# A change to a kernel

A Trainium2 kernel in raw Bass. Each change is traced through the code before it is run; then its result is given, and at the end why.

## The inputs

From the reference program:

~~~python
D_MODEL = 1024
BATCH = 1
SEQ = 1024
DEPTH = 1
N_MIXERS = 4
EPS = 1e-6
SB_HEADS = 16
SB_HEAD_DIM = D_MODEL // SB_HEADS
SB_WIDTH = SB_HEADS * SB_HEAD_DIM
SB_BLOCK = 128
HG_HEAD_DIM = 128
HG_WIDTH = D_MODEL
HG_HEADS = HG_WIDTH // HG_HEAD_DIM
HG_CHUNK = 64
M2_WIDTH = 2 * D_MODEL
M2_HEAD_DIM = 64
M2_HEADS = M2_WIDTH // M2_HEAD_DIM
M2_GROUPS = 8
M2_STATE = 128
M2_CONV = 4
M2_CHUNK = 128
M2_CONV_DIM = M2_WIDTH + 2 * M2_GROUPS * M2_STATE
M2_IN = M2_WIDTH + M2_CONV_DIM + M2_HEADS
RET_HEADS = 4
RET_QK_DIM = D_MODEL // RET_HEADS
RET_V_WIDTH = 2 * D_MODEL
RET_V_DIM = RET_V_WIDTH // RET_HEADS
RET_CHUNK = 128
RET_ROT_BASE = 10000.0
RET_IN = 2 * D_MODEL + 2 * RET_V_WIDTH
kernel_name = "hybrid_interleaved_sb_hgrn2_ssd_retention"
F32 = jnp.float32
_drawn_inputs = setup_inputs
def setup_inputs(seed: int = 0) -> dict:
    key = jax.random.key(seed)
    ks = jax.random.split(key, 24)
    nA, nB, nC, nD = (_layers_of(m) for m in range(N_MIXERS))
    def w(k, shape, fan_in):
        return jax.random.normal(k, shape, F32) * (fan_in ** -0.5)
    def gain(k, shape):
        return 1.0 + 0.02 * jax.random.normal(k, shape, F32)
    dt0 = jnp.exp(jax.random.uniform(ks[12], (nC, M2_HEADS), F32, math.log(1e-3), math.log(1e-1)))
    return {
        "x": jax.random.normal(ks[0], (BATCH, SEQ, D_MODEL), F32),
        "norm_g": gain(ks[1], (DEPTH, D_MODEL)),
        "sb_w_in": w(ks[2], (nA, D_MODEL, 4 * SB_WIDTH), D_MODEL),
        "sb_w_out": w(ks[3], (nA, SB_WIDTH, D_MODEL), SB_WIDTH),
        "hg_w_in": w(ks[4], (nB, D_MODEL, 4 * HG_WIDTH), D_MODEL),
        "hg_lb_logits": 0.5 * jax.random.normal(ks[5], (DEPTH, HG_WIDTH), F32),
        "hg_norm_g": gain(ks[6], (nB, HG_WIDTH)),
        "hg_w_out": w(ks[7], (nB, HG_WIDTH, D_MODEL), HG_WIDTH),
        "m2_w_in": w(ks[8], (nC, D_MODEL, M2_IN), D_MODEL),
        "m2_conv_w": w(ks[9], (nC, M2_CONV, M2_CONV_DIM), M2_CONV),
        "m2_conv_b": 0.02 * jax.random.normal(ks[10], (nC, M2_CONV_DIM), F32),
        "m2_dt_bias": dt0 + jnp.log(-jnp.expm1(-dt0)),
        "m2_a_log": jnp.log(jax.random.uniform(ks[13], (nC, M2_HEADS), F32, 1.0, 16.0)),
        "m2_d": gain(ks[14], (nC, M2_HEADS)),
        "m2_norm_g": gain(ks[15], (nC, M2_WIDTH)),
        "m2_w_out": w(ks[16], (nC, M2_WIDTH, D_MODEL), M2_WIDTH),
        "ret_w_in": w(ks[17], (nD, D_MODEL, RET_IN), D_MODEL),
        "ret_w_out": w(ks[18], (nD, RET_V_WIDTH, D_MODEL), RET_V_WIDTH),
        "final_g": gain(ks[19], (D_MODEL,)),
    }
def setup_inputs(seed=0):
    import zlib
    import numpy as np
    out = dict(_drawn_inputs(seed))
    spreads = {}
    factors = {'norm_g': 4.656, 'final_g': 2.838}
    for name, (base, spread) in spreads.items():
        noise = np.random.default_rng([zlib.crc32(name.encode()), seed]).standard_normal(out[name].shape)
        drawn = base * np.exp(spread * noise) if base else spread * noise
        out[name] = __import__('jax').numpy.asarray(drawn.astype(out[name].dtype))
    for name, factor in factors.items():
        out[name] = (out[name] * factor).astype(out[name].dtype)
    return out
~~~

## The kernel

This version passes the check below. Parts that the changes do not touch are left out, as marked.

~~~python
from contextlib import ExitStack
import concourse.bass as bass
from concourse import mybir
ALU = mybir.AluOpType
ACT = mybir.ActivationFunctionType
F32 = mybir.dt.float32
F32R = mybir.dt.float32r
U8 = mybir.dt.uint8
P = 128
D = 1024
S = 1024
HEADS = 16
HD = D // HEADS
PAIRS = HEADS // 2
KB = D // P
HALF = 512
GQ = HALF // P
SLOTS = 16
EPS = 1e-6
SCALE = HD ** -0.5
UNITS0 = 3
# ... lines 22 to 29 left out
        blocks = (2 * (s % 4), 2 * (s % 4) + 1) if grp else (s % 4,)
# ... lines 31 to 48 left out
def is_first(p):
    return isinstance(p, int) and p == 0
def wait(eng, sem, value):
    if not isinstance(value, int) or value > 0:
        eng.wait_ge(sem, value)
# ... lines 54 to 71 left out
def evac_at(p, s):
    if s % 2 or is_tail(p) or (is_first(p) and s == 0):
        return None
    number = 2 * UNITS0 + 8 * p + s // 2 - 1
    if s == 0:
        return "g", 1, number
    if is_last(p):
        return ("g", s // 4 - 1, 2 * UNITS0 + 8 * p + s // 4 - 1) if s in (4, 8) else None
    return kind_of(p, s - 1), ((s - 1) % 4) // 2, number
def gate_at(p, s):
    evac = evac_at(p, s)
# ... lines 83 to 92 stand in the diff
EARLY = [(n, b) for n in [*range(PARTIAL_TILES), *ORDER[:BANKS]] for b in range(PAIRS - 1)]
EARLY_BY_SLOT = {(PAIRS - 1, s): n for s, n in zip(range(8, 16), (2, 2, 2, 1, 4, 3, 3, 3))}
EARLY_BY_SLOT |= {(PAIRS, s): 4 for s in range(5)}
X_COUNT = [sum(ORDER[m] >= PARTIAL_TILES for m in range(at % 4, at + 1, 4)) for at in range(2 * KB)]
# ... lines 97 to 102 left out
def stick_breaking_layer(nc, x, norm_g, w_in, w_out, final_g, out):
    o_hi_dram = nc.dram_tensor("o_hi_scratch", [PAIRS, P, S], F32).ap()
    o_lo_dram = nc.dram_tensor("o_lo_scratch", [PAIRS, P, S], F32).ap()
    with ExitStack() as ctx:
# ... lines 107 to 112 left out
        hT = sb("hT", [P, 2, KB, S], F32R)
        arena = sb("arena", [P, 2, 4, 2 * S], F32R)
        w_raw = sb("w_raw", [P, 2, HALF])
        a_g = [sb("a_group0", [P, GQ, HALF]), sb("a_group1", [P, GQ, S])]
# ... lines 117 to 123 left out
        ident = sb("ident", [P, P])
        restart = sb("restart", [P, S], U8)
        g_col = sb("g_col", [P, KB])
        ssq = sb("ssq", [P, 2 * KB])
        rstd = sb("rstd", [P, KB])
        mean_sq = sb("mean_sq", [P, KB])
        newton = sb("newton", [P, KB])
        eps_col = sb("eps_col", [P, 1])
        with nc.sbuf_tensor("w_split", [P, 2, 2, KB, P], F32R) as w_split:
            pass
        wo_raw = sb("wo_raw", [P, WO_RING, HALF])
# ... lines 135 to 140 stand in the diff
            return arena[:, par, 2 if swapped else 1, hh * S:(hh + 1) * S]
        def v_of(par):
            return arena[:, par, 3, :].rearrange("p (b x d) -> p b x d", b=KB, x=4)
        def w_out_of(half, hl):
            return arena[:, half, 2 * hl:2 * hl + 2, :].rearrange("p a (b n) -> p (a b) n", n=HALF)
        z_ps = [ps(f"z_ps{b}", [P, S]) for b in range(2)]
        t_ps = [ps(f"t_ps{b}", [P, HALF]) for b in range(2)]
        proj_ps = ps("proj_ps", [P, HALF])
        o_ps = ps("o_ps", [P, HALF])
        z_banks = [z[:, c:c + HALF] for z in z_ps for c in (0, HALF)]
        y_banks = [proj_ps] + z_banks
# ... lines 152 to 155 left out
        x_squared = sem("x_squared")
        mean_ready = sem("mean_ready")
        root_ready = sem("root_ready")
        rstd_ready = sem("rstd_ready")
        x_scaled = sem("x_scaled")
        x_scaled_act = sem("x_scaled_act")
        xt_done = sem("xt_done")
        xt_hi = sem("xt_hi")
        xt_lo = sem("xt_lo")
        w_loaded = [sem(f"w_loaded{b}") for b in range(2)]
        w_hi = sem("w_hi")
        w_ready = sem("w_ready")
        proj_done = sem("proj_done")
        stage_ready = sem("stage_ready")
        qk_hi = sem("qk_hi")
        qk_split = sem("qk_split")
# ... lines 172 to 179 left out
        t_done = sem("t_done")
# ... lines 181 to 189 left out
        o_loaded = [[sem(f"o_loaded{half}_{b}") for b in range(PAIRS - 1)] for half in range(2)]
# ... lines 191 to 208 left out
        x_squared_dve = sem("x_squared_dve")
# ... lines 210 to 222 left out
        def split_of(p, half):
            if is_tail(p):
                cols = slice(half * HALF, (half + 1) * HALF)
                return hT[:, 0, PAIRS - 1, cols], hT[:, 1, PAIRS - 1, cols]
            return o_split[:, 0, :], o_split[:, 1, :]
        def load_x_block(eng, b):
            eng.dma_start(x_blocks[b], x[b * P:(b + 1) * P, :]).then_inc(x_loaded[b], 16)
# ... lines 230 to 241 left out
        def _(sp):
            wo_v = w_out.rearrange("(b p) n -> b p n", p=P)
            def load_w(n, half, buf, columns):
                wait(sp, w_ready, n - 1)
# ... lines 246 to 265 stand in the diff
            swap_k(0, 0)
            def slot(p, par, s):
                if s % 4 < 2 and not (isinstance(p, int) and p >= PAIRS - 1):
                    m = s // 4
                    columns = p + (2 * KB + 1, 1, 3 * KB, KB + 2)[m]
                    load_w(2 * (UNITS0 + 1 + m) + 8 * p + s % 4, s % 4, s % 4, columns)
                if s in (3, 7) and not is_first(p) and not is_tail(p):
                    half = s // 4
                    sp.wait_ge(o_lo, 2 * p - 1 + half)
                    for dram, hl in ((o_hi_dram, 0), (o_lo_dram, 1)):
                        sp.dma_start(dram[bass.ds(p - 1, 1), :, half * HALF:(half + 1) * HALF]
                                     .rearrange("a p n -> (a p) n"),
                                     o_split[:, hl, :].bitcast(F32)).then_inc(o_stored, 16)
# ... lines 279 to 282 left out
            with sp.Fori(0, (PAIRS - 4) // 2) as two:
# ... lines 284 to 293 left out
            def load_wo(n):
                if n == 0:
                    sp.wait_ge(proj_done, 2 * UNITS0 + 8 * (PAIRS - 1))
                wait(sp, wo_ready, n - WO_RING + 1)
                sp.dma_start(wo_raw[:, n % WO_RING, :], wo_v[n % KB, :, (n // KB) * HALF:(n // KB + 1) * HALF]
                             ).then_inc(wo_loaded[n % WO_RING], 16)
            def load_o(half, b):
                cols = slice(half * HALF, (half + 1) * HALF)
                for dram, hl in ((o_hi_dram, 0), (o_lo_dram, 1)):
                    sp.dma_start(hT[:, hl, b, cols].bitcast(F32), dram[b, :, cols]).then_inc(o_loaded[half][b], 16)
# ... lines 304 to 306 left out
            sp.wait_ge(proj_done, 2 * UNITS0 + 8 * (PAIRS - 1) + 1)
            sp.wait_ge(o_stored, 64 * (PAIRS - 2))
# ... lines 309 to 319 left out
            sp.wait_ge(o_stored, 64 * (PAIRS - 1))
            load_o(0, PAIRS - 2)
            for n in range(PARTIAL_TILES):
                sp.wait_ge(gate_ready, 2 * PAIRS - 1 + n)
                sp.dma_start(stage[:, n, :], x[n * P:(n + 1) * P, 0:HALF]).then_inc(xs_loaded[n], 16)
            sp.wait_ge(proj_done, 2 * UNITS0 + 8 * (PAIRS - 1) + 2)
            for b in range(PAIRS - 1):
                load_o(1, b)
            def load_x(n):
                wait(sp, y_sum, n - 3)
                if n == 0:
                    sp.wait_ge(t_done, t_base(PAIRS))
# ... lines 332 to 338 left out
            sp.wait_ge(a_ready, SLOTS * PAIRS)
# ... lines 340 to 347 left out
            sp.wait_ge(out_ready, KB)
            sp.dma_start(out[S - P:S, HALF:S], out_of(KB - 1)[1]).then_inc(stored[(KB - 1) % 2], 16)
        @block.tensor
        def _(pe):
            def project(ring, bank, half, b):
                for n, (wl, hl) in enumerate(((0, 0), (0, 1), (1, 0))):
                    mm = nc.tensor.matmul(bank[:, :], w_split[:, ring, wl, b, :],
                                          hT[:, hl, b, half * HALF:(half + 1) * HALF],
                                          start=(b == 0 and n == 0), stop=(b == KB - 1 and n == 2))
                return mm
            def transpose_v(t_index, t_bank, half_index, buf):
                pe.wait_ge(stage_ready, half_index + 1)
                wait(pe, t_lo, t_index - 1)
                for b in range(GQ):
# ... lines 362 to 396 stand in the diff
                at = ORDER.index(n)
                partial = n < PARTIAL_TILES and b < PAIRS - 1
                last = PAIRS - 2 if partial else KB - 1
                first = PAIRS - 1 if n < PARTIAL_TILES and not partial else 0
                if n == 0 and partial or n == ORDER[0] and b == KB - 1 or n == KB:
                    pe.wait_ge(wo_ready, n // KB * KB + b + 1)
                if n in (0, GQ) and b < PAIRS - 1:
                    pe.wait_ge(o_loaded[n // GQ][b], 32)
                if n == ORDER[0] and b == PAIRS - 1:
                    pe.wait_ge(o_lo, 2 * PAIRS)
                if b == first:
                    if n == 0 and partial:
                        pe.wait_ge(stage_ready, 2 * UNITS0 + 8 * (PAIRS - 1) + 2)
# ... lines 410 to 415 left out
                bank = proj_ps if partial else y_banks[at % BANKS]
                for m, (ol, wl) in enumerate(((0, 0), (0, 1), (1, 0))):
                    mm = nc.tensor.matmul(bank[:, :], hT[:, ol, b, tokens], w_out_of(nh, wl)[:, b, :],
                                          start=(b == first and m == 0), stop=(b == last and m == 2))
                if partial and b == last:
                    mm.then_inc(partial_done, 1)
                return mm
            def scores(p, par, s):
                hh, i = s // 8, s % 8
                width = P * (i + 1)
                if s == 0:
# ... lines 427 to 433 stand in the diff
                    c0, c1 = max(c, first), min(c + HALF, first + max(width, 2 * P))
                    for swapped in (False, True):
                        mm = nc.tensor.matmul(z[:, c0:c1], q, k_of(par, hh, swapped)[:, c0 - first:c1 - first],
                                              start=not swapped, stop=swapped)
                mm.then_inc(z_ready, 1)
            def project_part(p, s):
                half, b0, b1 = proj_part(p, s)
                unit = 0 if is_last(p) else s // 4
                if half == 0:
                    pe.wait_ge(w_ready, 2 * UNITS0 + 8 * p + 2 * unit + b0 // 4 + 1)
                if b0 == 0:
                    pe.wait_ge(stage_ready, 2 * UNITS0 + 8 * p + 2 * unit + half - (is_first(p) and s == 0))
                for b in range(b0, b1 + 1):
                    mm = project((UNITS0 + unit) % 2, proj_ps, half, b)
                if b1 == KB - 1:
                    mm.then_inc(proj_done, 1)
            def slot(p, par, s):
# ... lines 451 to 456 stand in the diff
                if v_t_at(p, s) is not None:
                    t = v_t_at(p, s)
                    transpose_v(t_base(p) + t, t % 2, 2 * UNITS0 + 8 * p + 2 + (s == 8), int(s == 8))
                if not is_tail(p) and s in proj_slots(p) and not q_late:
                    project_part(p, s)
                if isinstance(p, int):
                    for _ in range(EARLY_BY_SLOT.get((p, s), 0)):
                        project_out(*early.pop(0))
                for t, av, ahh, grp, j in av_at(p, s):
                    apar = 1 - par if s < 5 else par
                    pe.wait_ge(t_lo, t_base(p) + t + 1)
                    if j == 0:
                        group = {1: -1, 5: 0, 9: 1, 13: 2}[s]
                        wait(pe, o_summed, 4 * p + group)
                    rel = max(0, j - GQ * grp)
                    for hl in range(2):
                        if rel == GQ - 1:
                            c, moving = HALF - 2 * P, aT_pad[:, hl, :]
# ... lines 475 to 477 left out
                        mm = nc.tensor.matmul(o_ps[:, c:HALF], v_of(apar)[:, j, 2 * ahh:2 * ahh + 2, :]
# ... lines 479 to 481 left out
                    mm.then_inc(av_done, 1)
                for t, av, thh, grp, j in units_at(p, s):
                    wait(pe, t_lo, t_base(p) + t - 1)
                    if j == 0:
                        pe.wait_ge(a_ready, SLOTS * p + (0 if s < 4 else 4 * (s // 4)))
                    for i2 in range(max(0, j - GQ * grp), GQ):
                        last = nc.tensor.transpose(t_ps[t % 2][:, i2 * P:(i2 + 1) * P],
                                                   a_g[grp][:, i2, j * P:(j + 1) * P], ident[:, :])
                    last.then_inc(t_done, 1)
# ... lines 491 to 493 left out
            for n in ORDER:
                for b in range(PAIRS - 1 if n in [*ORDER[:BANKS], *range(PARTIAL_TILES)] else 0, KB):
                    mm = project_out(n, b)
                mm.then_inc(y_done, 1)
        @block.scalar
        def _(act):
            for b in range(0, KB, 2):
                load_x_block(act, b)
            act.wait_ge(consts_ready, 2)
            def root(cols, ready, count):
                act.wait_ge(ready, count)
                nc.scalar.activation(rstd[:, cols], ssq[:, cols], ACT.Sqrt, scale=1.0 / D,
                                     bias=eps_col[:, :]).then_inc(root_ready, 1)
            nc.scalar.activation(newton[:, 0:1], eps_col[:, :], ACT.Sqrt).then_inc(table_loaded, 1)
            def square_x(n, b):
                act.wait_ge(x_loaded[b], 16)
# ... lines 510 to 541 stand in the diff
                                     t_ps[t_bank][:, :].rearrange("p (b x d) -> p b x d", b=GQ, x=2),
                                     ACT.Copy).then_inc(t_hi, 1)
            def to_stage(bank, h, buf):
# ... lines 545 to 560 stand in the diff
                    rows = slice(HD * hh, HD * hh + HD)
                    to = q_of(par, hh) if kind == "q" else k_of(par, hh, False)
                    last = nc.scalar.activation(to[rows, cols], stage[rows, half, :], ACT.Copy)
                last.then_inc(qk_hi, 1)
            def split_hi_w(ring, part, unit):
                act.wait_ge(proj_done, 2 * unit - 2)
                act.wait_ge(w_loaded[part], 16 * unit + 16)
# ... lines 568 to 573 stand in the diff
                if evac:
                    kind, half, h = evac
                    if kind == "g" and (s == 0 or not is_last(p)):
                        act.wait_ge(qk_split, 4 * p + (4 if s == 0 else 7 + half))
                    elif kind == "v":
                        act.wait_ge(qk_split, 4 * p + 5 + half)
# ... lines 580 to 586 stand in the diff
                    if kind in "kq":
                        act.wait_ge(stage_ready, h + 1)
                        heads_hi(kind, 1 - par, half)
                if gate_at(p, s):
                    half, number = gate_at(p, s)
                    act.wait_ge(stage_ready, evac[2] + 1)
                    wait(act, o_gated, number - 1)
                    nc.scalar.activation(gate[:, half * HALF:(half + 1) * HALF], stage[:, half, :],
                                         ACT.Sigmoid).then_inc(gate_sig, 1)
                if s % 4 == 1 and av_at(p, s - 1) and (not is_tail(p) or s < 9):
                    _, av, ohh, grp, _ = av_at(p, s - 1)[-1]
                    act.wait_ge(av_done, av_base(p) + av + 1)
                    if ohh == 0:
                        wait(act, o_lo, 2 * p - 1 + grp)
                    rows = slice(HD * ohh, HD * ohh + HD)
                    other = slice(HD - HD * ohh, 2 * HD - HD * ohh)
                    nc.scalar.activation(oT[rows, grp * HALF:(grp + 1) * HALF], o_ps[other, :],
                                         ACT.Copy).then_inc(o_shift, 1)
                for t, av, _, grp, j in (units_at(p, s - 1) if s else av_at(p, 0)):
                    rel = max(0, j - GQ * grp)
                    act.wait_ge(t_done, t_base(p) + t + 1)
                    wait(act, av_done, av_base(p) + av - 1)
                    to = aT_pad[:, 0, P:2 * P] if rel == GQ - 1 else aT[:, av % 2, 0, rel * P:HALF]
                    nc.scalar.activation(to, t_ps[t % 2][:, rel * P:HALF], ACT.Copy).then_inc(t_hi, 1)
                if s in (2, 6) and not is_first(p):
                    half = s // 4
                    act.wait_ge(o_gated, 2 * p - 1 + half)
                    if not is_tail(p):
                        wait(act, o_stored, 64 * (p - 1) + 32 * half)
                    nc.scalar.activation(split_of(p, half)[0], oT[:, half * HALF:(half + 1) * HALF],
                                         ACT.Copy).then_inc(o_hi, 1)
# ... lines 618 to 620 left out
                width, grp, first = P * (i + 1), i // GQ, z_offset(i)
                act.wait_ge(z_ready, SLOTS * p + s + 1)
                wait(act, a_ready, SLOTS * p + s - 1)
                nc.scalar.activation(rest[:, s % 2, S - width:S], z_ps[s % 2][:, first:first + width], ACT.Sigmoid,
                                     scale=-SCALE).then_inc(rest_ready, 1)
                nc.scalar.activation(a_g[grp][:, i % GQ, 0:width], z_ps[s % 2][:, first:first + width], ACT.Sigmoid,
                                     scale=SCALE).then_inc(beta_ready, 1)
                if v_t_at(p, s) is not None:
                    t = v_t_at(p, s)
                    v_hi(1 - par, s // 8, t_base(p) + t, t % 2)
                if s % 4 in (1, 2) and not is_last(p):
                    split_hi_w((UNITS0 + 1 + s // 4) % 2, s % 4 - 1, UNITS0 + 4 * p + s // 4 + 1)
                if is_last(p):
                    for n in WO_BY_SLOT.get(s, ()):
                        wait_wo(act, n)
                        nc.scalar.activation(w_out_of(0, 0)[:, n, :], wo_raw[:, n % WO_RING, :], ACT.Copy
                                             ).then_inc(wo_hi, 1)
            over_pairs(act, slot)
            for at, n in enumerate(ORDER):
                act.wait_ge(y_sum, at + 1)
                wait(act, y_squared, at)
                nc.scalar.activation(rest[:, 0, 0:HALF], y_of(n), ACT.Square, accum_out=ssq[:, n:n + 1]
                                     ).then_inc(y_squared, 1)
                if n >= KB:
# ... lines 645 to 651 stand in the diff
                    act.dma_start(out[b * P:(b + 1) * P, 0:HALF], out_of(b)[0]).then_inc(stored[b % 2], 16)
                    if b < KB - 1:
                        act.wait_ge(out_ready, b + 1)
                        act.dma_start(out[b * P:(b + 1) * P, HALF:S], out_of(b)[1]).then_inc(stored[b % 2], 16)
            for odd in range(2):
# ... lines 657 to 680 stand in the diff
            def square_x(n, b):
                dve.wait_ge(x_loaded[b], 16)
                wait(dve, x_squared_dve, n)
                nc.vector.tensor_tensor_reduce(gate[:, :], x_blocks[b], x_blocks[b], 1.0, 0.0, ALU.mult, ALU.add,
                                               ssq[:, b:b + 1]).then_inc(x_squared_dve, 1)
            def scale_x(blocks):
# ... lines 687 to 723 stand in the diff
                cols = slice(half * HALF, (half + 1) * HALF)
                for hh in range(2):
                    rows = slice(HD * hh, HD * hh + HD)
                    to = q_of(par, hh) if kind == "q" else k_of(par, hh, False)
                    last = nc.vector.tensor_copy(to[rows, cols], stage[rows, buf, :])
                last.then_inc(qk_hi, 1)
            def heads_lo(kind, par, half, buf, count):
                dve.wait_ge(qk_hi, count)
                cols = slice(half * HALF, (half + 1) * HALF)
                for hh in range(2):
                    rows = slice(HD * hh, HD * hh + HD)
                    other = slice(HD - HD * hh, 2 * HD - HD * hh)
                    to = q_of(par, hh) if kind == "q" else k_of(par, hh, False)
                    last = nc.vector.tensor_tensor(to[other, cols], stage[rows, buf, :],
                                                   to[rows, cols].bitcast(F32), ALU.subtract)
                last.then_inc(qk_split, 1)
            def v_lo(par, half, t_index, t_bank):
                dve.wait_ge(t_hi, t_index + 1)
                blocks = slice(GQ * half, GQ * half + GQ)
                nc.vector.tensor_tensor(v_of(par)[:, blocks, 1:3, :],
# ... lines 744 to 764 stand in the diff
            def heads_out(p, s):
                if s % 4 == 1 and av_at(p, s - 1) and (not is_tail(p) or s < 9):
                    _, _, ohh, grp, _ = av_at(p, s - 1)[-1]
                    group = {1: -1, 5: 0, 9: 1, 13: 2}[s]
                    dve.wait_ge(o_shift, 4 * p + group)
                    rows = slice(HD * ohh, HD * ohh + HD)
                    cols = slice(grp * HALF, (grp + 1) * HALF)
                    nc.vector.tensor_tensor(oT[rows, cols], o_ps[rows, :], oT[rows, cols], ALU.add
                                            ).then_inc(o_summed, 1)
                for t, av, _, grp, j in (units_at(p, s - 1) if s else av_at(p, 0)):
                    rel = max(0, j - GQ * grp)
                    dve.wait_ge(t_hi, t_base(p) + t + 1)
                    if rel == GQ - 1:
                        hi, lo = aT_pad[:, 0, P:2 * P], aT_pad[:, 1, P:2 * P]
                    else:
                        hi, lo = aT[:, av % 2, 0, rel * P:HALF], aT[:, av % 2, 1, rel * P:HALF]
                    nc.vector.tensor_tensor(lo, t_ps[t % 2][:, rel * P:HALF], hi.bitcast(F32), ALU.subtract
                                            ).then_inc(t_lo, 1)
            def slot(p, par, s):
# ... lines 784 to 786 left out
                if evac:
                    kind, half, h = evac
                    if kind in "kq":
                        heads_lo(kind, 1 - par, half, half, 4 * p + 5 + half + (2 if kind == "q" else 0))
                if gate_at(p, s):
                    half, number = gate_at(p, s)
                    dve.wait_ge(gate_sig, number + 1)
                    cols = slice(half * HALF, (half + 1) * HALF)
# ... lines 795 to 798 left out
                if s in (2, 6) and not is_first(p):
# ... lines 800 to 802 left out
                    nc.vector.tensor_tensor(lo, oT[:, half * HALF:(half + 1) * HALF], hi.bitcast(F32),
                                            ALU.subtract).then_inc(o_lo, 1)
# ... lines 805 to 831 left out
            for at, n in enumerate(ORDER):
# ... lines 833 to 835 left out
                if n >= KB:
                    if b == 0:
                        dve.wait_ge(fg_loaded, 16)
                    wait(dve, stored[b % 2], 32 * (b // 2))
# ... lines 840 to 847 left out
                if n >= KB:
                    wait(dve, y_squared, n - 1)
                nc.vector.tensor_tensor(y_of(n), y_banks[at % BANKS][:, :], addend, ALU.add
                                        ).then_inc(y_sum, 1)
                if n < KB:
                    continue
                dve.wait_ge(y_sum, at + 1)
                weigh(b, 1)
                dve.wait_ge(y_squared, n + 1)
# ... lines 857 to 863 stand in the diff
        @block.gpsimd
        def _(pool):
            pool.dma_start(g_col[:, :], norm_g).then_inc(g_loaded, 16)
            nc.gpsimd.memset(ident[:, :], 0.0).then_inc(zeros_ready, 1)
            pool.wait_ge(zeros_ready, 1)
            nc.gpsimd.affine_select(out=ident[:, :], in_=ident[:, :], compare_op=ALU.not_equal, fill=1.0, base=0,
                                    pattern=[[-1, P]], channel_multiplier=1).then_inc(consts_ready, 1)
# ... lines 871 to 883 stand in the diff
                    pool.wait_ge(o_summed, 4 * p - 1 + half)
                    pool.wait_ge(gate_ready, 2 * p - 1 + half)
                    cols = slice(half * HALF, (half + 1) * HALF)
                    nc.gpsimd.tensor_tensor(oT[:, cols], oT[:, cols], gate[:, cols], ALU.mult
# ... lines 888 to 892 left out
                a = a_g[i // GQ][:, i % GQ, 0:width]
                if is_first(p) and s == 0:
# ... lines 895 to 899 left out
                if s % 2 and not is_last(p):
                    part = s % 4 // 2
                    lo_w(2 * (UNITS0 + 4 * p + s // 4 + 1) + part, (UNITS0 + 1 + s // 4) % 2, part)
# ... lines 903 to 925 left out
~~~

## The check

Each version is built for the chip and then run in the instruction-level simulator with its race detector on. The run must end, and the outputs must be finite and agree with the reference within bounds. A version can fail by a data race, a semaphore race, a deadlock, NaN or inf, wrong values, a read of memory that it has not written, or a refusal by the build. The simulator fills memory that was never written with NaN and refuses most reads of bytes that still belong to an earlier tile.

## Change 1, to the kernel above

~~~diff
--- before.py
+++ after.py
@@ -83,10 +83,13 @@
     if not evac or evac[0] != "g":
         return None
     return evac[1], 2 * p - 1 if s == 0 else 2 * p + evac[1]
-PROLOGUE = (("k", 0), ("v", 0), ("k", 1), ("v", 1), ("q", 0), ("q", 1))
+PROLOGUE = (("k", 0), ("v", 0), ("q", 0), ("k", 1), ("v", 1), ("q", 1))
+ROOTS = 3
 X_ACT, X_DVE = (3, 6, 7), (0, 1, 2, 4, 5)
 X_SCALED = [(1, X_ACT.index(b) + 1) if b in X_ACT else (0, X_DVE.index(b) + 1) for b in range(KB)]
-WARM_UP = 34
+WARM_UP = 48
+X_UNITS = [(b, 0, 2) for b in range(KB)] + [(b, 2, 2) for b in range(KB)] + [(b, GQ, GQ) for b in range(KB)]
+UNITS_X = len(X_UNITS)
 BANKS = 5
 PARTIAL_TILES = 2
 ORDER = [*range(PARTIAL_TILES, KB), *range(PARTIAL_TILES), *range(KB, 2 * KB)]
@@ -135,6 +138,14 @@
         x_blocks = ([a_g[1][:, b, :] for b in range(4)]
                     + [a_g[0][:, 2 * b:2 * b + 2, :].rearrange("p a n -> p (a n)") for b in range(2)]
                     + [rest[:, b, 0:S] for b in range(2)])
+        wq_split = arena[:, 1, 3, :].rearrange("p (l b n) -> p l b n", l=2, b=KB)
+        def first_w(n):
+            unit, part = n // 2, n % 2
+            to = wq_split if unit == 2 else w_split[:, unit % 2]
+            return to[:, 0, 4 * part:4 * part + 4, :], to[:, 1, 4 * part:4 * part + 4, :]
+        def x_unit(u):
+            b, first, count = X_UNITS[u]
+            return b, slice(first * P, (first + count) * P), z_banks[u % 4][:, 0:count * P]
         def q_of(par, hh):
             return arena[:, par, 0, hh * S:(hh + 1) * S]
         def k_of(par, hh, swapped):
@@ -246,20 +257,19 @@
                 sp.dma_start(w_raw[:, buf, :], w_in[bass.ds(columns, 1), half, :, :]
                              .rearrange("a p n -> (a p) n")).then_inc(w_loaded[buf], 16)
             def swap_k(p, par):
-                sp.wait_ge(qk_split, 4 * p + 2)
+                sp.wait_ge(qk_split, 4 * p + (3 if is_first(p) else 2))
                 wait(sp, z_ready, SLOTS * p - SLOTS)
                 for hh in range(2):
                     for to in range(2):
                         sp.dma_start(k_of(par, hh, True)[HD * to:HD * to + HD, :].bitcast(F32),
                                      k_of(par, hh, False)[HD * (1 - to):HD * (1 - to) + HD, :].bitcast(F32)
                                      ).then_inc(k_swapped, 16)
-            for b in (1, 3):
-                load_x_block(sp, b)
+            load_x_block(sp, 1)
             kinds = (1, 2, 0)
             for n in range(2 * UNITS0):
                 load_w(n, n % 2, n % 2, kinds[n // 2] * KB)
                 if n == 1:
-                    for b in (5, 7):
+                    for b in (3, 5, 7):
                         load_x_block(sp, b)
             for half in range(2):
                 load_w(2 * UNITS0 + half, half, half, KB + 1)
@@ -362,35 +372,53 @@
                     last = nc.tensor.transpose(t_ps[t_bank][:, b * P:(b + 1) * P],
                                                stage[:, buf, b * P:(b + 1) * P], ident[:, :])
                 last.then_inc(t_done, 1)
-            def transpose_x(n):
-                half, b = n // KB, n % KB
-                wait(pe, xt_lo, n - 3)
-                for i in range(4):
-                    scaled, count = X_SCALED[4 * half + i]
-                    pe.wait_ge((x_scaled, x_scaled_act)[scaled], count)
-                    last = nc.tensor.transpose(z_banks[n % 4][:, i * P:(i + 1) * P],
-                                               x_blocks[4 * half + i][:, b * P:(b + 1) * P], ident[:, :])
+            def transpose_x(u):
+                b, first, count = X_UNITS[u]
+                wait(pe, xt_lo, u - 3)
+                for i in range(count):
+                    scaled, done = X_SCALED[first + i]
+                    pe.wait_ge((x_scaled, x_scaled_act)[scaled], done)
+                    last = nc.tensor.transpose(z_banks[u % 4][:, i * P:(i + 1) * P],
+                                               x_blocks[first + i][:, b * P:(b + 1) * P], ident[:, :])
                 last.then_inc(xt_done, 1)
+            def project_first(unit, bank, cols, b):
+                weights = wq_split if unit == 2 else w_split[:, unit]
+                for n, (wl, hl) in enumerate(((0, 0), (0, 1), (1, 0))):
+                    mm = nc.tensor.matmul(bank, weights[:, wl, b, :], hT[:, hl, b, cols],
+                                          start=(b == 0 and n == 0), stop=(b == KB - 1 and n == 2))
+                return mm
             pe.wait_ge(consts_ready, 2)
-            pe.wait_ge(x_squared, 1)
             for n in range(WARM_UP):
                 nc.tensor.transpose(z_banks[0][:, 0:P], ident[:, :], ident[:, :])
-            for n in range(4):
-                transpose_x(n)
+            for u in range(4):
+                transpose_x(u)
+            for quarter in range(2):
+                for unit, bank in enumerate((proj_ps, o_ps)):
+                    cols = slice(quarter * 2 * P, (quarter + 1) * 2 * P)
+                    for b in range(KB):
+                        pe.wait_ge(xt_lo, KB * quarter + b + 1)
+                        pe.wait_ge(w_ready, 2 * unit + b // 4 + 1)
+                        mm = project_first(unit, bank[:, cols], cols, b)
+                        if quarter + unit < 2 and b // 4 == unit:
+                            transpose_x((4, 8)[unit] + b % 4)
+                        if quarter == 1 and unit == 0 and b < 4:
+                            transpose_x(12 + b)
+                    if quarter == 1:
+                        mm.then_inc(proj_done, 1)
             for h, (kind, half) in enumerate(PROLOGUE):
-                unit = "kvq".index(kind)
+                if h < 2:
+                    continue
                 wait(pe, stage_ready, h - 1)
                 for b in range(KB):
-                    pe.wait_ge(xt_lo, KB * half + b + 1)
-                    pe.wait_ge(w_ready, 2 * unit + b // 4 + 1)
-                    mm = project(unit % 2, (proj_ps, o_ps)[h % 2], half, b)
-                    if h == 0 and b < 4:
-                        transpose_x(b + 4)
-                    if h == 1:
-                        transpose_x(KB + b)
+                    pe.wait_ge(xt_lo, 2 * KB + (b + 1 if half else 0))
+                    pe.wait_ge(w_ready, 2 * "kvq".index(kind) + b // 4 + 1)
+                    mm = project_first("kvq".index(kind), (proj_ps, o_ps)[h % 2][:, :],
+                                       slice(half * HALF, (half + 1) * HALF), b)
+                    if h == 2:
+                        transpose_x(2 * KB + b)
                 mm.then_inc(proj_done, 1)
-                if h in (2, 4):
-                    transpose_v(h // 2 - 1, h // 2 - 1, h - 1, 1)
+                if h == 2:
+                    transpose_v(0, 0, 1, 1)
             early = list(EARLY)
             def project_out(n, b):
                 nh, tokens = n // KB, slice((n % KB) * P, (n % KB + 1) * P)
@@ -427,7 +455,7 @@
                     pe.wait_ge(qk_split, 4 * p + 4)
                     pe.wait_ge(k_swapped, 64 * p + 64)
                     if is_first(p):
-                        pe.wait_ge(xt_lo, 2 * KB)
+                        pe.wait_ge(xt_lo, UNITS_X)
                 wait(pe, beta_ready, SLOTS * p + s - 1)
                 z, q, first = z_ps[s % 2], q_of(par, hh)[:, i * P:(i + 1) * P], z_offset(i)
                 for c in range(0, first + width, HALF):
@@ -451,6 +479,7 @@
                 q_late = is_first(p) and s == 0
                 if q_late:
                     project_part(p, s)
+                    transpose_v(1, 1, 4, 0)
                 if not is_tail(p):
                     for block in {0: (s, s + 1), 1: ()}.get(s % 8, (s,)):
                         scores(p, par, block)
@@ -510,32 +539,40 @@
                 wait(act, x_squared, n)
                 nc.scalar.activation(oT[:, :], x_blocks[b], ACT.Square,
                                      accum_out=ssq[:, b:b + 1]).then_inc(x_squared, 1)
-            def hi_x(n):
-                half, b = n // KB, n % KB
-                act.wait_ge(xt_done, n + 1)
-                nc.scalar.activation(hT[:, 0, b, half * HALF:(half + 1) * HALF], z_banks[n % 4][:, :],
-                                     ACT.Copy, scale=g_col[:, b:b + 1]).then_inc(xt_hi, 1)
+            def hi_x(u):
+                b, cols, bank = x_unit(u)
+                act.wait_ge(xt_done, u + 1)
+                nc.scalar.activation(hT[:, 0, b, cols], bank, ACT.Copy, scale=g_col[:, b:b + 1]).then_inc(xt_hi, 1)
+            def scale_x(b, number):
+                act.wait_ge(rstd_ready, 5 * number)
+                nc.scalar.activation(x_blocks[b], x_blocks[b], ACT.Copy, scale=rstd[:, b:b + 1]
+                                     ).then_inc(x_scaled_act, 1)
+            def hi_first_w(n):
+                act.wait_ge(w_loaded[n % 2], 16 * (n // 2 + 1))
+                nc.scalar.activation(first_w(n)[0], w_raw[:, n % 2, :].rearrange("p (b n) -> p b n", b=4),
+                                     ACT.Copy).then_inc(w_hi, 1)
             square_x(0, 0)
+            act.wait_ge(x_squared_dve, 1)
+            root(slice(0, 2), x_squared, 1)
+            hi_first_w(0)
+            hi_first_w(1)
             square_x(1, 2)
-            act.wait_ge(x_squared_dve, 2)
-            root(slice(0, 4), x_squared, 2)
-            square_x(2, 4)
-            def scale_x(blocks):
-                for b in blocks:
-                    nc.scalar.activation(x_blocks[b], x_blocks[b], ACT.Copy, scale=rstd[:, b:b + 1]
-                                         ).then_inc(x_scaled_act, 1)
-            act.wait_ge(rstd_ready, 5)
-            scale_x(X_ACT[:1])
             act.wait_ge(g_loaded, 16)
-            for n in range(KB):
-                hi_x(n)
-                if n in (3, 4):
-                    square_x(n, n + 3)
-                if n == 5:
-                    act.wait_ge(x_squared_dve, 3)
-                    root(slice(4, 8), x_squared, 5)
-            act.wait_ge(rstd_ready, 10)
-            scale_x(X_ACT[1:])
+            for u in range(4):
+                hi_x(u)
+            square_x(2, 3)
+            root(slice(2, 4), x_squared, 3)
+            for u in range(4, KB):
+                hi_x(u)
+            scale_x(3, 2)
+            for u in range(KB, 2 * KB):
+                hi_x(u)
+                if u in (KB + 1, KB + 3):
+                    square_x(3 + (u - KB) // 2, 4 + u - KB - 1)
+            act.wait_ge(x_squared_dve, 3)
+            root(slice(4, 8), x_squared, 5)
+            scale_x(6, 3)
+            scale_x(7, 3)
             def v_hi(par, half, t_index, t_bank):
                 act.wait_ge(t_done, t_index + 1)
                 nc.scalar.activation(v_of(par)[:, GQ * half:GQ * half + GQ, 0:4:3, :],
@@ -545,16 +582,15 @@
                 act.wait_ge(proj_done, h + 1)
                 nc.scalar.activation(stage[:, buf, :], bank[:, :], ACT.Copy).then_inc(stage_ready, 1)
             for h, (kind, half) in enumerate(PROLOGUE):
-                if h in (2, 4):
-                    act.wait_ge(qk_split, h // 2)
-                if h in (3, 5):
-                    act.wait_ge(t_done, h // 2)
+                if h in (2, 4, 5):
+                    act.wait_ge(qk_split, {2: 1, 4: 2, 5: 3}[h])
+                if h == 3:
+                    act.wait_ge(t_done, 1)
                 to_stage((proj_ps, o_ps)[h % 2], h, h % 2)
-                if h == 0:
-                    for n in range(KB, 2 * KB):
-                        hi_x(n)
-                if h in (3, 5):
-                    v_hi(0, h // 2 - 1, h // 2 - 1, h // 2 - 1)
+                if h == 1:
+                    for u in range(2 * KB, UNITS_X):
+                        hi_x(u)
+                    v_hi(0, 0, 0, 0)
             def heads_hi(kind, par, half):
                 cols = slice(half * HALF, (half + 1) * HALF)
                 for hh in range(2):
@@ -568,6 +604,7 @@
                 nc.scalar.activation(w_split[:, ring, 0, 4 * part:4 * part + 4, :],
                                      w_raw[:, part, :].rearrange("p (b n) -> p b n", b=4), ACT.Copy
                                      ).then_inc(w_hi, 1)
+            v_hi(0, 1, 1, 1)
             act.wait_ge(w_hi, 2 * UNITS0 + 2)
             def slot(p, par, s):
                 evac = evac_at(p, s)
@@ -580,7 +617,8 @@
                     elif kind == "q":
                         act.wait_ge(t_done, t_base(p) + STEADY[8 if half else 6][0] + 1)
                     elif is_first(p):
-                        act.wait_ge(qk_split, 3 + half)
+                        act.wait_ge(qk_split, 4)
+                        act.wait_ge(t_done, 2)
                     else:
                         act.wait_ge(gate_ready, 2 * p - 1 + half)
                     to_stage(proj_ps, h, half)
@@ -645,7 +683,7 @@
                     b = n - KB
                     root(slice(b, b + 1), ssq_summed, b + 1)
                     act.wait_ge(y_weighted, 2 * b + 1)
-                    act.wait_ge(rstd_ready, 5 * (b + 3))
+                    act.wait_ge(rstd_ready, 5 * (b + ROOTS + 1))
                     nc.scalar.activation(out_of(b)[0], out_of(b)[0], ACT.Copy, scale=rstd[:, b:b + 1]
                                          ).then_inc(out_ready_act, 1)
                     act.wait_ge(out_ready_act, b + 1)
@@ -657,24 +695,34 @@
                 act.wait_ge(stored[odd], 16 * KB)
         @block.vector
         def _(dve):
-            def split_hi_w(ring, part):
-                nc.vector.tensor_copy(w_split[:, ring, 0, 4 * part:4 * part + 4, :],
-                                      w_raw[:, part, :].rearrange("p (b n) -> p b n", b=4)).then_inc(w_hi, 1)
-            def rsqrt(cols, n):
+            def next_w(n):
+                dve.wait_ge(w_loaded[n % 2], 16 * (n // 2 + 1))
+                nc.vector.tensor_copy(first_w(n)[0], w_raw[:, n % 2, :].rearrange("p (b n) -> p b n", b=4)
+                                      ).then_inc(w_hi, 1)
+            def rsqrt_steps(cols, n):
                 r, m, t = rstd[:, cols], mean_sq[:, cols], newton[:, cols]
                 nc.vector.tensor_scalar(m, ssq[:, cols], 1.0 / D, EPS, ALU.mult, ALU.add).then_inc(mean_ready, 1)
+                yield
                 dve.wait_ge(root_ready, n + 1)
                 nc.vector.reciprocal(r, r).then_inc(rstd_ready, 1)
+                yield
                 dve.wait_ge(mean_ready, n + 1)
                 dve.wait_ge(rstd_ready, 5 * n + 1)
                 nc.vector.tensor_tensor(t, r, r, ALU.mult).then_inc(rstd_ready, 1)
+                yield
                 dve.wait_ge(rstd_ready, 5 * n + 2)
                 nc.vector.tensor_tensor(t, t, m, ALU.mult).then_inc(rstd_ready, 1)
+                yield
                 dve.wait_ge(rstd_ready, 5 * n + 3)
                 nc.vector.tensor_scalar(t, t, -0.5, 1.5, ALU.mult, ALU.add).then_inc(rstd_ready, 1)
+                yield
                 dve.wait_ge(rstd_ready, 5 * n + 4)
                 nc.vector.tensor_tensor(r, r, t, ALU.mult).then_inc(rstd_ready, 1)
                 dve.wait_ge(rstd_ready, 5 * n + 5)
+                yield
+            def rsqrt(cols, n):
+                for _ in rsqrt_steps(cols, n):
+                    pass
             nc.vector.memset(aT_pad[:, :, 0:P].bitcast(F32), 0.0)
             nc.vector.memset(eps_col[:, :], EPS)
             nc.vector.memset(rest[:, :, S:S + 1], 0.0).then_inc(consts_ready, 1)
@@ -687,37 +735,42 @@
                 for b in blocks:
                     nc.vector.tensor_scalar(x_blocks[b], x_blocks[b], rstd[:, b:b + 1], None,
                                             ALU.mult).then_inc(x_scaled, 1)
-            def lo_x(n):
-                half, b = n // KB, n % KB
-                cols = slice(half * HALF, (half + 1) * HALF)
-                dve.wait_ge(xt_hi, n + 1)
-                nc.vector.scalar_tensor_tensor(hT[:, 1, b, cols], z_banks[n % 4][:, :], g_col[:, b:b + 1],
+            def lo_x(u):
+                b, cols, bank = x_unit(u)
+                dve.wait_ge(xt_hi, u + 1)
+                nc.vector.scalar_tensor_tensor(hT[:, 1, b, cols], bank, g_col[:, b:b + 1],
                                                hT[:, 0, b, cols].bitcast(F32), ALU.mult, ALU.subtract
                                                ).then_inc(xt_lo, 1)
-            def next_w(n):
-                dve.wait_ge(w_loaded[n % 2], 16 * (n // 2 + 1))
-                split_hi_w((n // 2) % 2, n % 2)
             square_x(0, 1)
-            square_x(1, 3)
             dve.wait_ge(table_loaded, 1)
-            dve.wait_ge(x_squared_dve, 2)
-            dve.wait_ge(x_squared, 2)
-            rsqrt(slice(0, 4), 0)
-            scale_x(X_DVE[:3])
-            next_w(0)
-            next_w(1)
+            dve.wait_ge(x_squared_dve, 1)
+            dve.wait_ge(x_squared, 1)
+            rsqrt(slice(0, 2), 0)
+            scale_x(X_DVE[:2])
             dve.wait_ge(g_loaded, 16)
-            for n in range(KB):
-                lo_x(n)
-                if n == 2:
-                    square_x(2, 5)
-                    next_w(2)
-                if n == 3:
+            for u in range(4):
+                lo_x(u)
+            next_w(2)
+            dve.wait_ge(x_squared, 3)
+            root_of_second = rsqrt_steps(slice(2, 4), 1)
+            for u in range(4, KB):
+                next(root_of_second)
+                lo_x(u)
+                if u == KB - 2:
                     next_w(3)
-                if n == 6:
-                    dve.wait_ge(x_squared, 5)
-                    dve.wait_ge(x_squared_dve, 3)
-                    rsqrt(slice(4, 8), 1)
+            for _ in root_of_second:
+                pass
+            scale_x(X_DVE[2:3])
+            square_x(1, 5)
+            for u in range(KB, 2 * KB):
+                lo_x(u)
+                if u == KB + 3:
+                    square_x(2, 7)
+                if u in (KB + 4, KB + 5):
+                    next_w(u - KB)
+            dve.wait_ge(x_squared, 5)
+            dve.wait_ge(x_squared_dve, 3)
+            rsqrt(slice(4, 8), 2)
             scale_x(X_DVE[3:])
             def heads_hi(kind, par, half, h, buf):
                 dve.wait_ge(stage_ready, h + 1)
@@ -744,21 +797,19 @@
                                         t_ps[t_bank][:, :].rearrange("p (b x d) -> p b x d", b=GQ, x=2),
                                         v_of(par)[:, blocks, 0:4:3, :].bitcast(F32), ALU.subtract
                                         ).then_inc(t_lo, 1)
-            for n in range(KB, 2 * KB):
-                lo_x(n)
-                if n == KB + 2:
-                    heads_hi("k", 0, 0, 0, 0)
-                    heads_lo("k", 0, 0, 0, 1)
             for h, (kind, half) in enumerate(PROLOGUE):
-                if h in (2, 4, 5):
+                if kind in "kq":
                     heads_hi(kind, 0, half, h, h % 2)
-                    heads_lo(kind, 0, half, h % 2, {2: 2, 4: 3, 5: 4}[h])
-                if h in (3, 5):
-                    v_lo(0, h // 2 - 1, h // 2 - 1, h // 2 - 1)
-                if h in (2, 3):
+                    heads_lo(kind, 0, half, h % 2, {0: 1, 2: 2, 3: 3, 5: 4}[h])
+                if h == 1:
+                    for u in range(2 * KB, UNITS_X):
+                        lo_x(u)
+                    v_lo(0, 0, 0, 0)
+                if h == 4:
                     dve.wait_ge(proj_done, h + 1)
-                    next_w(2 * h)
-                    next_w(2 * h + 1)
+                    next_w(2 * UNITS0)
+                    next_w(2 * UNITS0 + 1)
+            v_lo(0, 1, 1, 1)
             def wo_hi_part(n):
                 wait_wo(dve, n)
                 nc.vector.tensor_copy(w_out_of(n // KB, 0)[:, n % KB, :], wo_raw[:, n % WO_RING, :]).then_inc(wo_hi, 1)
@@ -857,7 +908,7 @@
                 nc.vector.tensor_tensor(ssq[:, b:b + 1], ssq[:, b:b + 1], ssq[:, n:n + 1], ALU.add
                                         ).then_inc(ssq_summed, 1)
                 dve.wait_ge(ssq_summed, b + 1)
-                rsqrt(slice(b, b + 1), 2 + b)
+                rsqrt(slice(b, b + 1), ROOTS + b)
                 dve.wait_ge(y_weighted, 2 * b + 2)
                 nc.vector.tensor_scalar(out_of(b)[1], out_of(b)[1], rstd[:, b:b + 1], None,
                                         ALU.mult).then_inc(out_ready, 1)
@@ -871,13 +922,18 @@
             nc.gpsimd.memset(restart[:, 0:S - P], 0)
             pool.wait_ge(consts_ready, 2)
             nc.gpsimd.tensor_copy(restart[:, S - P:S], ident[:, :]).then_inc(restart_ready, 1)
+            def lo_first_w(n):
+                pool.wait_ge(w_hi, n + 1)
+                hi, lo = first_w(n)
+                nc.gpsimd.tensor_tensor(lo, w_raw[:, n % 2, :].rearrange("p (b n) -> p b n", b=4),
+                                        hi.bitcast(F32), ALU.subtract).then_inc(w_ready, 1)
             def lo_w(n, ring, part):
                 pool.wait_ge(w_hi, n + 1)
                 to = w_split[:, ring, :, 4 * part:4 * part + 4, :]
                 nc.gpsimd.tensor_tensor(to[:, 1], w_raw[:, part, :].rearrange("p (b n) -> p b n", b=4),
                                         to[:, 0].bitcast(F32), ALU.subtract).then_inc(w_ready, 1)
             for n in range(2 * UNITS0 + 2):
-                lo_w(n, (n // 2) % 2, n % 2)
+                lo_first_w(n)
             def slot(p, par, s):
                 if s in (1, 5) and not is_first(p):
                     half = s // 4
~~~

### Trace

1. Hunks in order.
- Constants: `PROLOGUE` reordered to k0, v0, q0, k1, v1, q1; `ROOTS = 3`, `WARM_UP = 48`; `X_UNITS` holds 24 units in place of 16 `hT` pieces.
- Helpers: `wq_split` in `arena[:, 1, 3, :]`, `first_w`, `x_unit` over `z_banks`.
- SP: `swap_k` count 3 for the first pair; order of x loads.
- PE: the x_squared wait goes; new `transpose_x`, `project_first`, a quarter loop on `proj_ps` and `o_ps`, and moved `transpose_v`; semaphores xt_done, xt_lo, w_ready, proj_done.
- PE scores and slot: `xt_lo` to `UNITS_X`, `transpose_v(1, 1, 4, 0)`.
- ACT: `hi_x` by unit, `hi_first_w`, three roots, `scale_x`, new stage waits, `v_hi` moved, rstd_ready count.
- DVE: `next_w`, `rsqrt_steps`, `lo_x` by unit, new square order, prologue heads.
- Pool: `lo_first_w`.

2. `wq_split` size: l·b·n = 2·8·128 = 2048 = 2·S elements, so the view fits. The region is `v_of(1)`, unused by pair 0's own operands. Unit 2 weights are written by `next_w(4)`, `next_w(5)` and `lo_first_w(4)`, `lo_first_w(5)`, and the q projections wait for `w_ready` 5 and 6. Those writes precede the first read.

3. w_hi now has two incrementers in the prologue. Could pool's `w_hi >= 2` be met by DVE's `next_w(2)` instead of ACT's `hi_first_w(1)`? DVE issues `next_w(2)` after `lo_x(3)`, which needs `xt_hi` 4. ACT issues `hi_x(3)` after `hi_first_w(1)`, and the Trainium skill's TensorE page calls the ScalarE queue strict FIFO. The count is therefore already 2, and the suspicion closes on `dve.wait_ge(xt_hi, u + 1)`.

4. Raw weight buffers: `load_w(2)` waits `w_ready` 1, so `lo_first_w(0)` has finished reading `w_raw[:, 0]`. Load 5 waits 4, load 7 waits 6. `first_w(6)` goes to `w_split[:, 1]`, last read by v half 1 at h = 4, and DVE waits `proj_done` 5 there. Ring 0 is next written by `split_hi_w` with unit 4, which waits `proj_done` 6. Both close.

5. Squares: ACT does blocks 0, 2, 3, then at u = 9 `square_x(3, 4)` and at u = 11 `square_x(4, 6)`. DVE does 1, 5, 7. Columns 0 to 7 of `ssq` are covered. Roots: 0:2 needs x_squared 1 and dve 1; 2:4 needs x_squared 3; 4:8 needs 5 and 3. The generator is advanced four times (mean, reciprocal, two products), then drained. `root_ready` 2 comes from ACT before `hi_x(4)`, so no cycle forms. rstd_ready for row b ends at 5·(3 + b) + 5, equal to `5 * (b + ROOTS + 1)`.

6. Accumulation: quarter 1 opens with `start` in the bank that holds the finished columns 0:256. The Trainium skill's PSUM page says a first matmul clears bits and not data, and the first group receives no further matmul. The old half survives.

7. Transpose schedule on PE, by hand. Before the loop units 0 to 3 are issued, so xt_done can reach 4. In the loop:
`if quarter + unit < 2 and b // 4 == unit: transpose_x((4, 8)[unit] + b % 4)`.
- quarter 0, unit 0: 0 < 2, b = 0..3, units 4, 5, 6, 7. Count 8.
- quarter 0, unit 1: 1 < 2, b = 4..7, units 8, 9, 10, 11. Count 12.
- quarter 1, unit 0: 1 + 0 = 1 < 2, and b // 4 == 0 for b = 0..3. The condition holds again and issues `transpose_x(4)` to `transpose_x(7)` a second time.
- quarter 1, unit 1: 2 < 2 is false.
The second `if quarter == 1 and unit == 0 and b < 4` adds units 12 to 15 on the same trips. In quarter 1 the order is thus 4, 12, 5, 13, 6, 14, 7, 15.

8. Is the repeat harmless? It ends in `last.then_inc(xt_done, 1)`, so after the repeated unit 4 the count is 13. Its own wait is `xt_lo` 1, long met. At quarter 1, b = 0 PE has waited `xt_lo` 9, so bank 0 is free from unit 8 and the repeated write itself harms no reader of unit 8.

9. ACT's side: `hi_x(12)` does `act.wait_ge(xt_done, 13)` and reads `z_banks[0][:, 0:256]`. The 13th increment is the repeated unit 4, not unit 12. PE then issues `transpose_x(12)`, whose waits are `xt_lo` 9 and the scales of blocks 2 and 3 (`x_scaled` 3 and `x_scaled_act` 1), all already met by unit 8. PE writes `z_banks[0][:, 0:256]` with nothing holding it behind ACT's read, and nothing holding ACT's read behind that write. ACT could also copy unit 4's data, blocks 0 and 1, into `hT` columns 256:512 of b = 4.

10. Could another wait order them? ACT between `hi_x(11)` and `hi_x(12)` runs only `square_x(4, 6)`, which waits `x_loaded[6]` and x_squared. That gives time, not order. DVE `lo_x(12)` follows `xt_hi` 13 and also reads bank 0, likewise unordered with `transpose_x(12)`. `hi_x(13)` waits 14, met by unit 12 itself, while bank 1 is still to be written by repeated 5 and by 13. The lead grows to four counts, and later units keep it. The PSUM page also makes a TensorE write beside a ScalarE read of one bank and quadrant a collision.

11. Remaining places. Could the extra counts be a semaphore race instead? All increments of xt_done come from PE, in its issue order, so each wait has one definite meeting increment; it is merely the wrong one. Deadlock: extra increments never withhold a `wait_ge`. `swap_k` count 3 matches k0, q0, k1. `transpose_v(0, 0, 1, 1)` waits `stage_ready` 2 and ACT reuses stage 1 only after `t_done` 1. `transpose_v(1, 1, 4, 0)` reads stage 0, which ACT refills after `t_done` 2. These close.

12. Ranking: the earliest fault is the missing order between `transpose_x(12)` and `hi_x(12)` on `z_banks[0]`, present on every schedule because the 13th increment precedes the write. Wrong values in `hT` would be a consequence. With the race detector on, the forecast is a data race on a PSUM bank in the prologue.

Verdict before the run: it fails with a data race (chance of passing: 4 in 100).

### Result

The version failed with a data race.

~~~text
PsumBankConflict: PSUM bank conflict (core 0): Activation READ(z_ps0) and the earlier PE WRITE(z_ps0) both use PSUM bank 0, partitions 0-31, and nothing orders them: the earlier instruction is PE instruction #127 and engine Activation is only synchronized with PE instructions through #125.
Prior Instruction I-678 :  PE Matmult wait:S[x_scaled_act]>=1 out=[dt.float32@z_ps0_set+128:[[1024, 128], [1, 128]]] in=[dt.float32@ident_set:[[128, 128], [1, 128]], dt.float32@a_group1_set+3584:[[4096, 128], [1, 128]]] start_tensor_calc=True stop_tensor_calc=True is_transpose=True tile_size=(128, 128) tile_position=(0, 0)  update:S[xt_done]++1
Current Instruction I-3455 : ACT Activation wait:S[xt_done]>=13 out=[dt.float32r@hT_set+4352:[[16384, 128], [1, 256]]] in=[dt.float32@z_ps0_set:[[1024, 128], [1, 256]], 0, dt.float32@g_col_set+4:[[8, 128], [1, 1]], 0] func=ActivationFunctionType.Copy  update:S[xt_hi]++1
~~~

## Trying a fix

Steps 7 to 9 found this. The PE write from `a_group1_set+3584` is unit 12's block 3 at b = 4; the Activation read waits `xt_done` 13, which the repeated unit 4 supplied. The repair must issue units 4 to 11 once, in quarter 0 only.

~~~diff
--- before.py
+++ after.py
@@ -400,5 +400,5 @@
                         pe.wait_ge(w_ready, 2 * unit + b // 4 + 1)
                         mm = project_first(unit, bank[:, cols], cols, b)
-                        if quarter + unit < 2 and b // 4 == unit:
+                        if quarter == 0 and b // 4 == unit:
                             transpose_x((4, 8)[unit] + b % 4)
                         if quarter == 1 and unit == 0 and b < 4:
~~~

PE now issues units 0 to 23 once each in order, so the wait of `hi_x(u)` for `xt_done` u + 1 is met by unit u itself. Units 12 to 15 still come from the second condition, before `xt_lo` 13 to 16 are needed, so no wait starves. The remaining risk is a fault later in the prologue, in the moved `transpose_v` or `wq_split`, that the first one hid; their counts agree by hand, so a pass is likely. Chance of passing: 88 in 100.

The patched version passed the check.

The run confirms the forecast: with each unit issued once, the prologue completes without the conflict, and no second fault showed behind it; the patched version was not run on a chip. The patch cures the fault. It gives up only the repeated transposes of units 4 to 7 in quarter 1; the quarter split, the weight order and the three roots stay.

## Why change 1 failed

The rule that decides the case is in the code: `hi_x(u)` waits for `xt_done` u + 1, a count that stands for unit u only while every unit is issued once and in order. Before the change the conditions `h == 0 and b < 4` and `h == 1`, after the first four, named each of the 16 pieces once.

A chip would be harmed: ACT could copy unit 4's stale data into `hT`, and the Trainium skill's PSUM page says a TensorE write beside a ScalarE read of one bank and quadrant raises a collision with wrong data.

The trace in hindsight. The forecast was right. Steps 7 to 9 decided it, and they hold on a recount. The result settles step 10's question whether some other wait orders the pair: none does. The trace named no second fault, and the patched version showed none. The lines behind its closures on `w_hi`, stage reuse and root counts stand unchanged in the patched version. No deciding step rested on left-out lines.

To carry over. When conditions in a nest of loops decide which numbered unit is issued, and each issue increments a counted semaphore, list every set of loop values for which each condition holds. Where the consumer's wait for count `u + 1` stands for unit u, check that the units increment the count once each and in that order.
